# A change to a kernel

A Trainium2 kernel in raw Bass. Each change is traced through the code before it is run; then its result is given, and at the end why.

## The inputs

From the reference program:

~~~python
D_MODEL = 1024
BATCH = 1
SEQ = 1024
DEPTH = 2
DEC_BATCH = 8
DEC_SEQ = 16
PAST_LEN = 256
CHUNK = 64
Q_BLOCK = 128
EPS = 1e-6
HEAD_DIM = 64
N_GROUPS = 4
GROUP_WIDTH = D_MODEL // N_GROUPS
MIX_WIDTH = N_GROUPS * GROUP_WIDTH
N_HEADS = GROUP_WIDTH // HEAD_DIM
ROT_DIM = HEAD_DIM // 4
ROPE_THETA = 500000.0
A_BAND = 8 * CHUNK
REL_CLIP = 128
MLA_Q_LORA = 384
MLA_KV_LORA = 128
MLA_NOPE = 64
MLA_ROPE = 32
MLA_V = HEAD_DIM
IDX_HEADS = 8
IDX_DIM = 32
DSA_TOPK = 256
FORGET_BIAS = 3.0
PLE_DIM = 256
N_QK_GAINS = 8
IN_WIDTH = sum(n for _, n in IN_SPLITS)
kernel_name = 'hybrid_streaming_encoder_step'
_drawn_inputs = setup_inputs
def setup_inputs(seed: int = 0) -> dict:
    key = jax.random.key(seed)
    ks = iter(jax.random.split(key, 40))
    def nrm(shape, scale=1.0):
        return scale * jax.random.normal(next(ks), shape, jnp.float32)
    a_past = min(A_BAND, PAST_LEN)
    return {
        'x_prompt': nrm((BATCH, SEQ, D_MODEL)),
        'x_sample': nrm((DEC_BATCH, DEC_SEQ, D_MODEL)),
        'cache_a_k': nrm((DEPTH, DEC_BATCH, a_past, N_HEADS, HEAD_DIM)),
        'cache_a_v': nrm((DEPTH, DEC_BATCH, a_past, N_HEADS, HEAD_DIM)),
        'cache_b_ckv': nrm((DEPTH, DEC_BATCH, PAST_LEN, MLA_KV_LORA)),
        'cache_b_krope': nrm((DEPTH, DEC_BATCH, PAST_LEN, MLA_ROPE)),
        'cache_c_k': nrm((DEPTH, DEC_BATCH, PAST_LEN, HEAD_DIM)),
        'cache_c_v': nrm((DEPTH, DEC_BATCH, PAST_LEN, HEAD_DIM)),
        'cache_c_idx_k': nrm((DEPTH, DEC_BATCH, PAST_LEN, IDX_DIM)),
        'cache_d_k': nrm((DEPTH, DEC_BATCH, PAST_LEN, N_HEADS, HEAD_DIM)),
        'cache_d_v': nrm((DEPTH, DEC_BATCH, PAST_LEN, N_HEADS, HEAD_DIM)),
        'cache_d_logf': jax.nn.log_sigmoid(FORGET_BIAS + nrm((DEPTH, DEC_BATCH, PAST_LEN, N_HEADS))),
        'p_prompt': nrm((DEPTH, BATCH, SEQ, PLE_DIM)),
        'p_sample': nrm((DEPTH, DEC_BATCH, DEC_SEQ, PLE_DIM)),
        'g_in': 1.0 + nrm((DEPTH, D_MODEL), 0.1),
        'w_in': nrm((DEPTH, D_MODEL, IN_WIDTH), D_MODEL ** -0.5),
        'g_qk': 1.0 + nrm((DEPTH, N_QK_GAINS, HEAD_DIM), 0.1),
        'g_rope': 1.0 + nrm((DEPTH, 2, MLA_ROPE), 0.1),
        'a_rel_bias': nrm((DEPTH, N_HEADS, 2 * REL_CLIP + 1), 0.2),
        'b_g_cq': 1.0 + nrm((DEPTH, MLA_Q_LORA), 0.1),
        'b_w_uq': nrm((DEPTH, MLA_Q_LORA, N_HEADS * (MLA_NOPE + MLA_ROPE)), MLA_Q_LORA ** -0.5),
        'b_g_ckv': 1.0 + nrm((DEPTH, MLA_KV_LORA), 0.1),
        'b_w_ukv': nrm((DEPTH, MLA_KV_LORA, N_HEADS * (MLA_NOPE + MLA_V)), MLA_KV_LORA ** -0.5),
        'd_b_f': FORGET_BIAS + nrm((DEPTH, N_HEADS), 0.5),
        'w_out': nrm((DEPTH, MIX_WIDTH, D_MODEL), MIX_WIDTH ** -0.5),
        'g_ple': 1.0 + nrm((DEPTH, D_MODEL), 0.1),
        'w_ple_gate': nrm((DEPTH, D_MODEL, D_MODEL), D_MODEL ** -0.5),
        'w_ple_proj': nrm((DEPTH, PLE_DIM, D_MODEL), PLE_DIM ** -0.5),
    }
def setup_inputs(seed=0):
    import zlib
    import numpy as np
    out = dict(_drawn_inputs(seed))
    spreads = {}
    factors = {'cache_b_krope': 3.038, 'cache_d_logf': 4.502, 'a_rel_bias': 8.0, 'b_g_cq': 8.0}
    for name, (base, spread) in spreads.items():
        noise = np.random.default_rng([zlib.crc32(name.encode()), seed]).standard_normal(out[name].shape)
        drawn = base * np.exp(spread * noise) if base else spread * noise
        out[name] = jnp.asarray(drawn.astype(out[name].dtype))
    for name, factor in factors.items():
        out[name] = (out[name] * factor).astype(out[name].dtype)
    return out
~~~

## The kernel

This version passes the check below. Parts that the changes do not touch are left out, as marked.

~~~python
from contextlib import ExitStack
import concourse.bass as bass
from concourse import mybir
ALU = mybir.AluOpType
ACT = mybir.ActivationFunctionType
F32 = mybir.dt.float32
BF16 = mybir.dt.bfloat16
F32R = mybir.dt.float32r
AX = mybir.AxisListType
P = 128
DM = 1024
KC = DM // P
DEPTH = 2
NT = 9
TP = 8
# ... lines 16 to 20 left out
A, B, C, D = range(4)
# ... lines 22 to 355 left out
def count_uses(order):
    ordinal, kinds, pj, tb, ob = {}, {}, {}, {}, {}
    for key in order:
        st = key[0]
        kinds[st] = kinds.get(st, 0) + 1
        ordinal[key] = kinds[st]
# ... lines 362 to 365 left out
        if st in ("turn_m", "turn_x"):
# ... lines 367 to 375 left out
    return ordinal, pj, tb, ob
def count_dmas():
    past, states, n, m = {}, {}, [0, 0], 0
    for g, p in PACKED:
        n[p % 2] += {A: 3, B: 3, C: 5, D: 6}[g]
        past[g, p] = n[p % 2]
# ... lines 382 to 384 left out
    return past, states
def build(nc, ins, outs, scratch):
    with ExitStack() as ctx:
        def sb(name, shape, dt=F32):
            return ctx.enter_context(nc.sbuf_tensor(name, shape, dt))
# ... lines 390 to 396 left out
        ident = sb("ident", [P, P])
        ident_h = sb("ident_h", [P, P], BF16)
        tri = sb("tri", [P, P])
        mask_chunk = sb("mask_chunk", [P, P], BF16)
        mask_causal = sb("mask_causal", [P, P], BF16)
        mask_new = sb("mask_new", [P, NQ])
        pick = sb("pick", [P, 64])
        rope_b = sb("rope_b", [P, 2, NT, 32])
        rope_c = sb("rope_c", [P, 2, NT, 16])
        half = sb("half", [P, 16])
        g_in_c = sb("g_in_c", [P, KC])
        g_ple_c = sb("g_ple_c", [P, KC])
        g_cq_c = sb("g_cq_c", [P, 3])
        gains = sb("gains", [P, 8, HD])
        g_ckv = sb("g_ckv", [P, CKV])
        g_rope = sb("g_rope", [P, 2, RR])
        b_f = sb("b_f", [P, H])
        w_uq = sb("w_uq", [P, 3, 384])
        hold_a = sb("hold_a", [P, 1024])
        hold_b = sb("hold_b", [P, 1280])
        hold_c = sb("hold_c", [P, 1280])
        hold_d = w_uq[:, :, :].rearrange("p c n -> p (c n)")
        iw8 = sb("iw8", [P, IH])
        iw_rows = sb("iw_rows", [P, NB])
        iqt = sb("iqt", [P, 2, P])
        ikt8 = sb("ikt8", [P, P])
        w_ukv = sb("w_ukv", [P, 512])
        xn_t = sb("xn_t", [P, KC, NT * P])
        w_buf = sb("w_buf", [P, KC * sum(BUF_COLS)])
        ct = sb("ct", [P, H * 1024])
        band = ct[:, 0:H * BAND].rearrange("p (h n) -> p h n", h=H)
        hold = {A: hold_a, B: hold_b, C: hold_c, D: hold_d}
        HELD = {A: (2, 2, GW), B: (3, 3, GW), C: (2, 1, HD), D: (2, 2, GW)}
        def q_held(g):
            n = HELD[g][0]
            return hold[g][:, 0:n * P].rearrange("p (c n) -> p c n", c=n)
        def k_held(g):
# ... lines 434 to 445 left out
        def load_chunk(sp, l, ci, signal):
            col, w, buf = CHUNKS[ci]
            col2, cut = (C_GATE_COL, 64) if col == C_V_COL else (col + w // 2, w // 2)
            for c0, lo, hi in ((col, 0, cut), (col2, cut, w)):
                sp.dma_start(chunk_view(ci)[:, :, lo:hi], lay(ins["w_in"], l)[:, c0:c0 + hi - lo]
                             .rearrange("(c p) n -> p c n", p=P)).then_inc(signal, 16)
        w_out = xn_t[:, :, :].rearrange("p c n -> p (c n)")[:, 0:KC * DM].rearrange("p (c n) -> p c n", c=KC)
        w_gate = w_buf[:, 0:KC * DM].rearrange("p (c n) -> p c n", c=KC)
        w_ple = w_buf[:, KC * DM:(KC + 2) * DM].rearrange("p (c n) -> p c n", c=2)
        def load_gate(sp, l, j):
            sp.dma_start(w_gate[:, :, 512 * j:512 * j + 512], lay(ins["w_gate"], l)[:, 512 * j:512 * j + 512]
# ... lines 457 to 461 left out
        xs, mixd = scratch["xs"], scratch["mix"]
        def lay(ap, l):
            dims = " ".join(f"d{i}" for i in range(1, ap.ndim))
            names = dims.split()
            if len(names) == 1:
# ... lines 467 to 472 stand in the diff
        s_id = sem("ident_built")
        with nc.Block() as block:
            @block.sync
            def _(sp):
                for dst, src in ((tri, "tri"), (mask_new, "mask_new"), (pick, "pick")):
                    sp.dma_start(dst[:, :], ins[src]).then_inc(s_load, 16)
                sp.dma_start(rope_b[:, :, :, :], ins["rope_b"]).then_inc(s_load, 16)
                sp.dma_start(rope_c[:, :, :, :], ins["rope_c"]).then_inc(s_load, 16)
                sp.wait_ge(s_load, 5 * 16)
            @block.gpsimd
            def _(pool):
                counts = {}
                def own(s):
                    counts[s.name] = counts.get(s.name, 0) + 1
# ... lines 487 to 526 left out
        t_full, t_free = sem("t_full"), sem("t_free")
# ... lines 528 to 539 left out
        gated, mixed, mix_stored, state_stored = sem("gated"), sem("mixed"), sem("mix_stored"), sem("state_stored")
        forget_in, forget_ln, forget_out = sem("forget_in"), sem("forget_ln"), sem("forget_out")
        forget_wide = sem("forget_wide")
        past_loaded = [sem("past_loaded0"), sem("past_loaded1")]
# ... lines 544 to 550 left out
        mix_in = [sem(f"mix_in{i}") for i in range(2)]
        x_in, p_in = [sem(f"x_in{i}") for i in range(3)], [sem(f"p_in{i}") for i in range(3)]
        a_full, b_full, c_full = sem("out_full"), sem("gate_full"), sem("ple_full")
        x1_ready, sg_tanh, x2_ready, x2_stored = sem("x1_ready"), sem("sg_tanh"), sem("x2_ready"), sem("x2_stored")
# ... lines 555 to 568 left out
        ordinal, pj_use, t_use, o_use = count_uses(order)
        ending = tail()
        ordinal3, pj_use3, t_use3, o_use3 = count_uses(ending)
# ... lines 572 to 578 left out
        for layer in range(DEPTH):
            with ExitStack() as mem, nc.Block() as block:
# ... lines 581 to 588 left out
                def _(sp):
                    def load(t):
                        if t >= XS:
                            sp.wait_ge(x_normed, t - XS + 1)
                        sp.dma_start(xt[:, t % XS, :], layer_x(layer, t)).then_inc(x_loaded[t % XS], 16)
                    load(0)
                    sp.dma_start(g_in_c[:, :], lay(ins["g_in"], layer)).then_inc(g_loaded, 16)
# ... lines 596 to 603 left out
                    sp.dma_start(band, lay(ins["bias_p"], layer)).then_inc(band_loaded, 16)
                    for dst, src in ((g_ple_c, "g_ple"), (g_cq_c, "g_cq")):
                        sp.dma_start(dst[:, :], lay(ins[src], layer)).then_inc(vec_loaded, 16)
# ... lines 607 to 615 left out
                def _(pool):
# ... lines 617 to 620 left out
                    for t in range(NT):
                        pool.wait_ge(x_squared, t + 1)
                        pool.tensor_scalar(st1[:, NT + t:NT + t + 1], st1[:, t:t + 1], EPS, None,
# ... lines 624 to 626 left out
                        pool.tensor_tensor(st1[:, NT + t:NT + t + 1], st1[:, NT + t:NT + t + 1],
# ... lines 628 to 630 left out
                def _(act):
                    counts = {}
                    def own(s):
                        counts[s.name] = counts.get(s.name, 0) + 1
                        act.wait_ge(s, counts[s.name])
                    def square(t):
# ... lines 637 to 639 left out
                        act.activation(sqj[:, :], xt[:, t % XS, :], ACT.Square, scale=DM ** -0.5,
# ... lines 641 to 643 left out
                    for t in range(NT):
                        if t + 1 < NT:
# ... lines 646 to 648 left out
                        act.wait_ge(t_full, 2 * t + 1)
# ... lines 650 to 655 left out
                def _(dve):
                    counts = {}
                    def own(s):
                        counts[s.name] = counts.get(s.name, 0) + 1
                        dve.wait_ge(s, counts[s.name])
                    def second_half(t):
                        dve.wait_ge(t_full, 2 * t + 2)
# ... lines 663 to 667 left out
                    for t in range(NT):
                        dve.wait_ge(x_rstd, t + 1)
                        if t >= 2:
                            dve.wait_ge(t_full, 2 * (t - 1))
                        dve.tensor_scalar(xn[:, t % 2, :], xt[:, t % XS, :], st1[:, NT + t:NT + t + 1], None,
# ... lines 673 to 678 left out
                    second_half(NT - 1)
# ... lines 680 to 685 left out
                def _(pe):
                    for t in range(NT):
                        pe.wait_ge(x_normed, t + 1)
                        for j in range(2):
# ... lines 690 to 693 left out
                                m = nc.tensor.transpose(tb[:, j, k * P:(k + 1) * P],
                                                        xn[:, t % 2, c * P:(c + 1) * P], ident[:, :])
                            m.then_inc(t_full, 1)
            clear_sems(of_first)
            with ExitStack() as mem, nc.Block() as block:
                def s2(name, shape, dt=F32):
                    return mem.enter_context(nc.sbuf_tensor(f"{name}_{layer}", shape, dt))
                kt = s2("kt", [P, 4, 1024])
                vv = s2("vv", [P, TP + 1, GW])
                def v_slot(g, t):
                    return vv[:, (TP * GROUPS.index(g) + t) % (TP + 1), :]
                def nf(h):
                    return ct[:, 1024 * h:1024 * h + 1024] if h < 2 else kt[:, h, :]
                def mask_of(t):
                    if t == 2:
                        return mask2[:, :]
                    return ct[:, mask_at(t):mask_at(t) + keys_of(C, t) // 2].bitcast(BF16)
                qt = s2("qt", [P, 2, 4, P])
                z = s2("z", [P, 1028])
                sq = s2("sq", [P, 512])
                sq2 = s2("sq2", [P, GW])
                qk = s2("qk", [P, 512])
# ... lines 716 to 718 left out
                eg = s2("eg", [P, GW])
                gate = s2("gate", [P, 2, GW])
                mixt = s2("mixt", [P, 2, GW])
                probs = s2("probs", [P, 2, 1024])
                pt = s2("pt", [P, 2, 1024])
                kr = s2("kr", [P, 2, RR])
                acc = s2("acc", [P, 2, 1024])
                mask2 = s2("mask2", [P, 384], BF16)
                ikt = s2("ikt", [P, TP * P])
                iqs = s2("iqs", [P, IH, P])
                iw = s2("iw", [P, 2, IH])
                idxs = s2("idxs", [P, 2, 512])
                zi = idxs[:, 1, 0:296]
                ik4 = s2("ik4", [P, 4, ID])
                top8 = s2("top8", [P, 8])
                fl = s2("fl", [P, 7, H])
# ... lines 735 to 738 left out
                lf_t = s2("lf_t", [H, P])
                stats = s2("stats", [P, 24])
                rstd = s2("rstd", [P, 24])
                nmx = s2("nmx", [P, 2])
                sm = s2("sm", [P, 8])
                rs = s2("rs", [P, 4])
                rt = s2("rt", [P, 2, 5 * 32])
# ... lines 746 to 750 left out
                def _(sp):
                    def states(g, t):
                        def put(name, src, row=t):
                            sp.dma_start(lay(outs[name], layer)[row], src).then_inc(state_stored, 16)
                        n = ordinal["nmul", g, t]
                        sp.wait_ge(qk_ready, n)
                        if g in (B, C):
                            sp.wait_ge(roped, ordinal["rope", g, t])
# ... lines 759 to 768 left out
                        if g == D:
                            put("d_k", qk[:, 256:512])
                            put("d_v", v_dst(g, t))
                            sp.wait_ge(forget_out, ordinal["forget", t])
                            put("d_lf", fl[:, 5, :])
                    def side(g):
                        if g == C:
                            sp.wait_ge(idx_rows, NT)
                            sp.dma_start(scratch["iw"], iw8[:, :]).then_inc(side_written, 16)
                            sp.wait_ge(side_written, 16 * ordinal["side", g])
# ... lines 779 to 782 left out
                        if g == D:
# ... lines 784 to 786 left out
                            sp.wait_ge(side_written, 16 * ordinal["side", g])
                    load_chunk(sp, layer, INDEX_CHUNK, rest_loaded)
                    sp.dma_start(w_uq[:, :, :], lay(ins["w_uq"], layer).rearrange("(c p) n -> p c n", p=P)
                                 ).then_inc(rest_loaded, 16)
                    sp.dma_start(w_ukv[:, :], lay(ins["w_ukv"], layer)).then_inc(rest_loaded, 16)
                    for st, *a in order:
# ... lines 793 to 796 left out
                        elif st == "load_w":
# ... lines 798 to 800 left out
                            load_chunk(sp, layer, ci, w_loaded[buf])
                        elif st == "last":
                            sp.wait_ge(pj_full, len(pj_use))
                            sp.dma_start(w_out, lay(ins["w_out"], layer).rearrange("(c p) n -> p c n", p=P)
                                         ).then_inc(out_w, 16)
                            sp.dma_start(w_ple, lay(ins["w_ple"], layer).rearrange("(c p) n -> p c n", p=P)
                                         ).then_inc(ple_w, 16)
                        elif st == "irows":
                            (t,) = a
                            sp.wait_ge(pj_free, pj_use["iproj", t])
                            sp.dma_start(lay(outs["c_ik"], layer)[t], zi[:, 256:288]).then_inc(ik_stored, 16)
                        elif st == "y":
# ... lines 813 to 818 stand in the diff
                    sp.wait_ge(side_loaded, 16 * IH)
                @block.tensor
                def _(pe):
                    def turn_bank(key):
                        n = t_use[key]
# ... lines 824 to 832 left out
                    def turn(b, srcs, rows=P):
                        for j, src in enumerate(srcs):
                            m = nc.tensor.transpose(b[0:rows, j * P:j * P + P], src, ident[:, :])
                        m.then_inc(t_full, 1)
# ... lines 837 to 848 left out
                    def scores(g, t, h):
# ... lines 850 to 855 left out
                        lo, n = first_key_tile(g, t) * P, keys_of(g, t)
                        masked = g in (B, D) or g == C and not indexed(t)
                        for k0 in range(0, n, 512):
                            k1 = min(k0 + 512, n)
                            for i in mine:
                                if g == B:
                                    l, r = qt[0:96, t % 2, i, :], kt[0:96, i, lo + k0:lo + k1]
                                else:
                                    q0 = 64 * (i % 2)
                                    l = qt[q0:q0 + 64, t % 2, i // 2, :]
                                    r = kt[q0:q0 + 64, 0 if g == C else i // 2, lo + k0:lo + k1]
# ... lines 867 to 883 left out
                    def values(g, t, pair):
                        if pair == 0:
                            o_bank(("pv", g, t))
                        lo, nk = first_key_tile(g, t), keys_of(g, t) // P
                        pe.wait_ge(t_free, t_use["tp", g, t, 2 * pair + 1, -(-nk // 4) - 1])
                        for k in range(nk):
                            for i in range(2):
                                c0 = 0 if g == C else (2 * pair + i) * HD
                                m = nc.tensor.matmul(ob[64 * i:64 * i + 64, pair * P:(pair + 1) * P],
                                                     v_slot(g, lo + k)[:, c0:c0 + HD], pt[:, i, k * P:(k + 1) * P],
# ... lines 894 to 896 left out
                    def turn_back(g, t):
                        pe.wait_ge(o_copied, ordinal["back", g, t])
# ... lines 899 to 902 left out
                    for st, *a in order:
# ... lines 904 to 910 left out
                        elif st == "tlat":
                            (t,) = a
                            pe.wait_ge(qk_ready, ordinal["nmul", B, t])
# ... lines 914 to 927 left out
                        elif st == "tqk":
                            g, t = a
                            if g == C:
                                pe.wait_ge(roped, ordinal["rope", C, t])
                            else:
                                pe.wait_ge(qk_ready, ordinal["nmul", g, t])
# ... lines 934 to 945 left out
                        elif st in ("tq", "tk"):
                            g, t = a
                            pe.wait_ge(roped2, ordinal["rope2", t])
# ... lines 949 to 955 left out
                        elif st == "tcum":
                            (t,) = a
                            b = turn_bank(("tcum", t))
                            if t < 8:
                                pe.wait_ge(forget_wide, ordinal["widen", t])
# ... lines 961 to 963 left out
                                m.then_inc(t_full, 1)
                            else:
                                pe.wait_ge(forget_out, ordinal["forget", t])
                                nc.tensor.transpose(b[0:H, 0:P], fl[:, 6, :], ident[:, :]).then_inc(t_full, 1)
                        elif st == "isc":
# ... lines 969 to 972 left out
                            nc.tensor.matmul(turn_bank(("isc", t, i, j))[:, 0:k1 - k0],
                                             iqs[:, i, :].bitcast(F32R), ikt[:, k0:k1].bitcast(F32R),
                                             start=True, stop=True).then_inc(t_full, 1)
# ... lines 976 to 984 left out
                def _(act):
# ... lines 986 to 989 left out
                    def link(ins):
                        ins.then_inc(act_step, 1)
# ... lines 992 to 994 left out
                    def turned(key):
                        act.wait_ge(t_full, t_use[key])
# ... lines 997 to 1001 left out
                    def evac(g, t, i):
                        n = PROJECTED.index((g, t))
                        act.wait_ge(pj_full, pj_use["proj", g, t, i])
                        if n and i == 0:
                            pg, ptile = PROJECTED[n - 1]
                            act.wait_ge(gated, ordinal["gate", pg, ptile])
                            if pg in (B, C):
                                act.wait_ge(roped, ordinal["rope", pg, ptile])
                            act.wait_ge(state_stored, 16 * n_states[pg, ptile])
                            if pg == B:
                                act.wait_ge(stats2_in, ordinal["nsum2", ptile])
# ... lines 1013 to 1044 left out
                    for st, *a in order:
                        if st == "proj":
                            evac(*a)
                        elif st == "iproj":
                            (t,) = a
                            act.wait_ge(pj_full, pj_use["iproj", t])
                            if t > 2:
                                act.wait_ge(idx_added, index_no(min(t, TP), 0))
                            if t:
                                act.wait_ge(ik_stored, 16 * t)
                                act.wait_ge(idx_rows, t)
                                act.wait_ge(t_full, t_use["tix", t - 1, index_turns(t - 1) - 1])
# ... lines 1057 to 1117 left out
                        elif st == "forget":
                            (t,) = a
                            act.wait_ge(forget_in, ordinal["forget", t])
# ... lines 1121 to 1153 left out
                        elif st == "back":
                            act.wait_ge(pv_done, 4 * ordinal[("back", *a)])
# ... lines 1156 to 1176 left out
                def _(dve):
# ... lines 1178 to 1181 left out
                    def link(ins):
                        ins.then_inc(dve_step, 1)
# ... lines 1184 to 1196 left out
                    for st, *a in order:
# ... lines 1198 to 1204 left out
                        elif st == "nmul":
                            g, t = a
                            n = PROJECTED.index((g, t))
                            dve.wait_ge(rstd_out, ordinal["rstd", g, t])
# ... lines 1209 to 1242 left out
                        elif st == "nmul2":
                            (t,) = a
                            dve.wait_ge(rstd2_out, ordinal["rstd2", t])
# ... lines 1246 to 1263 left out
                        elif st == "forget":
# ... lines 1265 to 1273 left out
                            dve.wait_ge(forget_in, ordinal["forget", t])
                            dve.wait_ge(forget_ln, ordinal["forget", t])
# ... lines 1276 to 1303 left out
                        elif st == "sm":
# ... lines 1305 to 1311 left out
                            if g != B and h == 3:
                                dve.wait_ge(t_full, t_use["tp", g, t, 1, -(-n // 512) - 1])
# ... lines 1314 to 1324 left out
                        elif st == "y":
# ... lines 1326 to 1330 left out
                            if n > 1:
                                dve.wait_ge(mix_stored, 16 * (n - 1))
# ... lines 1333 to 1336 left out
                            dve.wait_ge(gated, ordinal["gate", g, t])
# ... lines 1338 to 1341 left out
                def _(pool):
# ... lines 1343 to 1346 left out
                    def link(ins):
                        ins.then_inc(pool_step, 1)
# ... lines 1349 to 1352 left out
                    def rotate(dst, x, n, w, table, t):
                        c = table[:, 0, t:t + 1, :].to_broadcast([P, n, w])
                        lo, hi = slice(0, w // 2), slice(w // 2, w)
# ... lines 1356 to 1368 left out
                    for st, *a in order:
                        if st == "rstd":
# ... lines 1371 to 1374 left out
                            else:
                                pool.wait_ge(stats_in, ordinal["nsum", g, t])
# ... lines 1377 to 1379 left out
                        elif st == "rstd2":
                            pool.wait_ge(stats2_in, ordinal["nsum2", a[0]])
                            inv_root(8, 20).then_inc(rstd2_out, 1)
                            own(rstd2_out)
                        elif st == "rope":
                            g, t = a
                            pool.wait_ge(qk_ready, ordinal["nmul", g, t])
# ... lines 1387 to 1394 left out
                        elif st == "irows":
                            (t,) = a
                            pool.wait_ge(pj_free, pj_use["iproj", t])
                            if t:
                                pool.wait_ge(t_full, t_use["tix", t - 1, index_turns(t - 1) - 1])
# ... lines 1400 to 1422 left out
                        elif st == "rope2":
                            (t,) = a
                            pool.wait_ge(normed2, ordinal["nmul2", t])
                            x = bq[:, :, 64:96]
                            link(rotate(x, x, H, RR, rope_b, t))
                            pool.wait_ge(roped, ordinal["rope", B, t])
# ... lines 1429 to 1432 left out
                            else:
                                def part(c, n, w):
                                    return ct[:, c:c + n * w].rearrange("p (n w) -> p n w", n=n)
# ... lines 1436 to 1441 left out
                        elif st == "widen":
                            (t,) = a
                            pool.wait_ge(forget_out, ordinal["forget", t])
                            pool.tensor_copy(lfw[:, :, :], fl[:, 6, :].unsqueeze(2)
                                             .to_broadcast([P, H, P])).then_inc(forget_wide, 1)
                            own(forget_wide)
            clear_sems(of_second)
# ... lines 1449 to 1462 stand in the diff
                q_diag = s3("q_diag", [P, 2, 3, 2, 64])
                acc8 = s3("acc8", [P, KEYS8])
                relu8 = s3("relu8", [P, 2, KEYS8])
                keys_now = s3("keys_now", [P, 2, GW])
                squares_now = s3("squares_now", [P, 2, GW])
                ot8 = s3("ot8", [P, 2, P])
                y8 = s3("y8", [P, GW])
                v_new = s3("v_new", [NQ, 2, 2, GW])
                v_lat = s3("v_lat", [P, 2, 4, GW])
                iq_diag = s3("iq_diag", [P, 2, 2, P])
                nlf = s3("nlf", [P, 2, KEYS8])
                bias_s = s3("bias_s", [P, KEYS8])
                zero_row = s3("zero_row", [P, KEYS8])
                wsel = s3("wsel", [P, 2, 64])
                top3 = s3("top3", [P, 8])
                stats3 = s3("stats3", [P, 4])
                rstd3 = s3("rstd3", [P, 4])
                nmx3 = s3("nmx3", [P, 2])
                sm3 = s3("sm3", [P, 2])
                rs3 = s3("rs3", [P, 1])
                out_half, gate_half = sc[:, 0, 0:512], sc[:, 0, 512:1024]
                scores_s, ple_half = sc[:, 1, 0:512], sc[:, 1, 512:1024]
# ... lines 1485 to 1491 stand in the diff
                    return past(p, 1536, 512).rearrange("p (b n) -> p b n", b=2)
                def ik_past(p):
                    return past(p, 1024, 512).rearrange("p (b n) -> p b n", b=2)
                def v_past(g, p, b2, blk):
                    k = 2 * b2 + blk
                    if g == B:
                        return v_lat[:, p % 2, k, :]
                    return past(p, 512 + k * P, P) if g == C else past(p, 1024 + k * GW, GW)
# ... lines 1500 to 1512 stand in the diff
                            sp.dma_start(dst, src).then_inc(past_loaded[p % 2], 16)
                        n = nth(g, p)
# ... lines 1515 to 1521 stand in the diff
                                get(nlf[64 * b2:64 * b2 + 64, p % 2, PAST:KEYS8],
                                    scratch["lf"].rearrange("h q (b k) -> b (h q) k", b=NB)[2 * p + b2])
                        for b2 in range(2):
                            b = 2 * p + b2
                            for j in range(2 if g == C else 1):
                                w = 64 if g == C else GW
                                get(v_new[:, p % 2, b2, w * j:w * (j + 1)], v_held(g)[b * NQ:(b + 1) * NQ, 0:w])
                    sp.dma_start(bias_s[:, :], lay(ins["bias_s"], layer)).then_inc(bias_loaded, 16)
                    for st, *a in ending:
                        if st == "load":
                            load(*a)
                        elif st == "load_pack":
                            load_pack(*a)
                        elif st == "load_gate":
                            load_gate(sp, layer, *a)
                        elif st == "store":
                            (t,) = a
                            sp.wait_ge(x2_ready, 2 * t + 2)
                            sp.dma_start(xs[bass.ds(layer + 1, 1), :, :, :].rearrange("a t p n -> (a t) p n")[t],
                                         xi[:, t % 3, :]).then_inc(x2_stored, 16)
                    sp.wait_ge(x2_stored, 16 * NT)
                @block.tensor
                def _(pe):
                    def turn_bank(key):
                        n = t_use3[key]
                        if n > 2:
                            pe.wait_ge(t_free, n - 2)
                        return tb[:, (n - 1) % 2, :]
                    def turn(b, srcs):
                        for j, src in enumerate(srcs):
                            m = nc.tensor.transpose(b[:, j * P:j * P + P], src, ident[:, :])
                        m.then_inc(t_full, 1)
# ... lines 1554 to 1556 left out
                    def product(bank, lhs, w, nk, j, lo=0, hi=None):
                        for k in range(lo, hi or nk):
# ... lines 1559 to 1561 left out
                    for st, *a in ending:
                        if st == "turn_m":
                            (t,) = a
                            if t < TP:
                                pe.wait_ge(mix_in[t % 2], 16 * (t // 2 + 1))
                            else:
                                pe.wait_ge(mixed, 4)
                            src = mi[:, t % 2, :] if t < TP else mi8[:, :]
                            for j in range(2):
                                turn(turn_bank(("turn_m", t, j)), [src[:, k * P:(k + 1) * P] for k in range(4 * j, 4 * j + 4)])
                        elif st == "turn_x":
                            (t,) = a
                            pe.wait_ge(xn_ready, t + 1)
                            for j in range(2):
                                turn(turn_bank(("turn_x", t, j)), [xn3[:, k * P:(k + 1) * P] for k in range(4 * j, 4 * j + 4)])
                        elif st == "out0":
# ... lines 1578 to 1580 left out
                            if j == 0:
                                pe.wait_ge(t_free, t_use3["turn_m", t, 1])
# ... lines 1583 to 1596 left out
                        elif st == "gate0":
# ... lines 1598 to 1600 left out
                            if j == 0:
                                pe.wait_ge(t_free, t_use3["turn_x", t, 1])
# ... lines 1603 to 1607 left out
                        elif st == "pj_past":
                            p, b2, blk = a
                            if (b2, blk) == (0, 0):
                                pe.wait_ge(past_loaded[p % 2], 16 * past_dmas[B, p])
# ... lines 1612 to 1621 left out
                        elif st == "isc8":
                            p, b2 = a
                            if b2 == 0:
                                pe.wait_ge(row_max, nth(C, p))
                                pe.wait_ge(past_loaded[p % 2], 16 * past_dmas[C, p])
# ... lines 1627 to 1647 left out
                        elif st == "sc8":
# ... lines 1649 to 1653 left out
                            pe.wait_ge(past_loaded[p % 2], 16 * past_dmas[g, p])
                            if g == B:
                                pe.wait_ge(t_free, t_use3["t_past", p, 1, 1])
# ... lines 1657 to 1669 left out
                        elif st == "tp8":
# ... lines 1671 to 1677 left out
                            m.then_inc(t_full, 1)
                        elif st == "pv8":
                            g, p = a
                            o_bank(("pv8", g, p))
                            pe.wait_ge(t_free, t_use3["tp8", g, p])
# ... lines 1683 to 1698 left out
                def _(act):
# ... lines 1700 to 1705 left out
                    def turned(key):
                        act.wait_ge(t_full, t_use3[key])
# ... lines 1708 to 1781 left out
                def _(pool):
# ... lines 1783 to 1786 left out
                    def link(ins):
                        ins.then_inc(pool_step, 1)
# ... lines 1789 to 1791 left out
                    for st, *a in ending:
                        if st == "out" and a[1] == 1:
                            t = a[0]
                            pool.wait_ge(x_squared, t + 1)
                            link(pool.tensor_scalar(st3[:, NT + t:NT + t + 1], st3[:, t:t + 1], EPS, None, ALU.add))
                            pool.tensor_tensor(st3[:, NT + t:NT + t + 1], st3[:, NT + t:NT + t + 1],
# ... lines 1798 to 1844 left out
                def _(dve):
                    counts = {}
                    def own(s):
                        counts[s.name] = counts.get(s.name, 0) + 1
                        dve.wait_ge(s, counts[s.name])
                    def link(ins):
                        ins.then_inc(dve_step, 1)
# ... lines 1852 to 1856 left out
                            link(dve.max(top3[:, :], x))
                            if r == rounds - 1 and rest:
                                link(dve.memset(top3[:, rest:8], TAKEN))
                            link(dve.match_replace(x, top3[:, :], x, TAKEN))
                    link(dve.memset(zero_row[:, :], 0.0))
                    for st, *a in ending:
                        if st == "out":
                            t, j = a
                            x1 = xi[:, t % 3, 512 * j:512 * j + 512]
                            if j == 0:
                                dve.wait_ge(x_in[t % 3], 16 * (t // 3 + 1))
                            dve.wait_ge(a_full, 2 * t + j + 1)
                            dve.tensor_tensor(x1, x1, out_half, ALU.add).then_inc(x1_ready, 1)
                            own(x1_ready)
                            if j == 1:
                                if t:
                                    dve.wait_ge(t_full, t_use3["turn_x", t - 1, 1])
                                dve.scalar_tensor_tensor(out=xn3[:, :], in0=xi[:, t % 3, :], scalar=1.0 / DM,
                                                         in1=xi[:, t % 3, :], op0=ALU.mult, op1=ALU.mult,
                                                         accum_out=st3[:, t:t + 1]).then_inc(x_squared, 1)
                                own(x_squared)
                        elif st == "xn":
                            (t,) = a
                            dve.wait_ge(x_rstd, t + 1)
                            dve.tensor_scalar(xn3[:, :], xi[:, t % 3, :], st3[:, NT + t:NT + t + 1], None,
                                              ALU.mult).then_inc(xn_ready, 1)
                            own(xn_ready)
                        elif st == "gate3":
                            t, j = a
                            s, x = sg[:, 512 * j:512 * j + 512], xi[:, t % 3, 512 * j:512 * j + 512]
                            dve.wait_ge(c_full, 2 * t + j + 1)
                            dve.wait_ge(sg_tanh, 2 * t + j + 1)
                            link(dve.scalar_tensor_tensor(out=s, in0=s, scalar=1.0, in1=ple_half,
                                                          op0=ALU.add, op1=ALU.mult))
                            dve.scalar_tensor_tensor(out=x, in0=s, scalar=0.5, in1=x, op0=ALU.mult,
                                                     op1=ALU.add).then_inc(x2_ready, 1)
                            own(x2_ready)
# ... lines 1894 to 1905 left out
                        elif st == "sm8":
                            g, p = a
                            n = nth(g, p)
                            if g == D:
                                dve.wait_ge(past_loaded[p % 2], 16 * past_dmas[D, p])
# ... lines 1911 to 1934 left out
                        elif st == "pv8":
                            g, p = a
                            dve.wait_ge(pv_done, nth(g, p) + 1)
                            if p == 0 and g:
                                dve.wait_ge(t_full, t_use3["y8", g - 1])
# ... lines 1940 to 1947 left out
                        elif st == "y8":
                            (g,) = a
                            dve.wait_ge(t_free, t_use3["y8", g])
# ... lines 1951 to 1968 left out
def kernel(**inputs):
# ... lines 1970 to 2003 left out
    past = {
# ... lines 2005 to 2011 left out
    ins = {
# ... lines 2013 to 2028 left out
    ins = {k: np.ascontiguousarray(v) for k, v in ins.items()}
# ... lines 2030 to 2035 left out
    scratch = {"xs": dout["xs"],
               "mix": nc.dram_tensor("mix_scratch", (NT, P, DM), F32, kind="Internal").ap(),
# ... lines 2038 to 2051 left out
~~~

## The check

Each version is built for the chip and then run in the instruction-level simulator with its race detector on. The run must end, and the outputs must be finite and agree with the reference within bounds. A version can fail by a data race, a semaphore race, a deadlock, NaN or inf, wrong values, a read of memory that it has not written, or a refusal by the build. The simulator fills memory that was never written with NaN and refuses most reads of bytes that still belong to an earlier tile.

## Change 1, to the kernel above

~~~diff
--- before.py
+++ after.py
@@ -467,6 +467,8 @@
                 return ap[bass.ds(l, 1), :].rearrange("a b -> (a b)")
             idx = (bass.ds(l, 1),) + (slice(None),) * (ap.ndim - 1)
             return ap[idx].rearrange(f"a {dims} -> (a {names[0]}) {' '.join(names[1:])}")
+        def past_slot(p):
+            return ct[:, 2048 * (p % 2):2048 * (p % 2) + 2048]
         def layer_x(l, t):
             return (xs[l] if l else ins["x0"])[t]
         s_load = sem("const_loaded")
@@ -813,6 +815,13 @@
                             g, t = a
                             sp.wait_ge(mixed, ordinal["y", g, t])
                             sp.dma_start(mixd[t, :, g * GW:(g + 1) * GW], mixt[:, t % 2, :]).then_inc(mix_stored, 16)
+                            if (g, t) == (C, 0):
+                                sp.dma_start(past_slot(0)[:, 0:2048], lay(ins["a_past"], layer)[0]
+                                             ).then_inc(past_loaded[0], 16)
+                                sp.dma_start(kt[:, 3, :], layer_x(layer, 0)).then_inc(x_in[0], 16)
+                            if g == C and t in (1, 2):
+                                sp.wait_ge(mix_stored, 16 * (ordinal["y", g, t] - 1))
+                                sp.dma_start(kt[:, t, :], mixd[t - 1]).then_inc(mix_in[t - 1], 16)
                     sp.wait_ge(mix_stored, 16 * len(STEPS))
                     sp.wait_ge(state_stored, 16 * n_states[PROJECTED[-1]])
                     sp.wait_ge(ik_stored, 16 * NT)
@@ -1449,14 +1458,14 @@
             with ExitStack() as mem, nc.Block() as block:
                 def s3(name, shape, dt=F32):
                     return mem.enter_context(nc.sbuf_tensor(f"{name}_{layer}", shape, dt))
+                sg = s3("sg", [P, DM])
                 mi = s3("mi", [P, 2, DM])
+                xi = s3("xi", [P, 3, DM])
                 mi8 = s3("mi8", [P, DM])
-                xi = s3("xi", [P, 3, DM])
                 p_t = s3("p_t", [P, 3, 2, P])
                 mi_t = s3("mi_t", [P, KC, P])
                 xn3 = s3("xn3", [P, DM])
                 xn3_t = s3("xn3_t", [P, KC, P])
-                sg = s3("sg", [P, DM])
                 st3 = s3("st3", [P, 2 * NT])
                 probs8 = s3("probs8", [P, 2, KEYS8])
                 pt8 = s3("pt8", [P, 2, 3 * P])
@@ -1485,7 +1494,7 @@
                 def nth(g, p):
                     return g * PACKS + p
                 def past(p, lo, n):
-                    return ct[:, 2048 * (p % 2) + lo:2048 * (p % 2) + lo + n]
+                    return past_slot(p)[:, lo:lo + n]
                 def kt_past(p, c):
                     return past(p, 512 * c, 512).rearrange("p (b n) -> p b n", b=2)
                 def ckv_past(p):
@@ -1500,13 +1509,13 @@
                 @block.sync
                 def _(sp):
                     def load(t):
-                        if t < TP:
-                            if t >= 2:
-                                sp.wait_ge(t_full, t_use3["turn_m", t - 2, 1])
+                        if 2 <= t < TP:
+                            sp.wait_ge(t_full, t_use3["turn_m", t - 2, 1])
                             sp.dma_start(mi[:, t % 2, :], mixd[t]).then_inc(mix_in[t % 2], 16)
                         if t >= 3:
                             sp.wait_ge(x2_stored, 16 * (t - 2))
-                        sp.dma_start(xi[:, t % 3, :], layer_x(layer, t)).then_inc(x_in[t % 3], 16)
+                        if t:
+                            sp.dma_start(xi[:, t % 3, :], layer_x(layer, t)).then_inc(x_in[t % 3], 16)
                         sp.dma_start(p_t[:, t % 3, :, :], lay(ins["p_t"], layer)[t]).then_inc(p_in[t % 3], 16)
                     def load_pack(g, p):
                         def get(dst, src):
@@ -1515,7 +1524,8 @@
                         if n >= 2:
                             sp.wait_ge(pv_done, n - 1)
                         lo, w = {A: (0, 2048), B: (1024, 1024), C: (0, 1536), D: (0, 2048)}[g]
-                        get(past(p, lo, w), lay(ins["abcd"[g] + "_past"], layer)[p])
+                        if n:
+                            get(past(p, lo, w), lay(ins["abcd"[g] + "_past"], layer)[p])
                         if g == D:
                             get(nlf[:, p % 2, 0:PAST], lay(ins["d_lf"], layer)[p])
                             for b2 in range(2):
~~~

### Trace

1. The hunks in order.
- Hunk 1 adds `past_slot(p)`, a view of `ct[:, 2048*(p%2) : +2048]`.
- Hunk 2 adds DMAs to the second block's sync queue, under "y". At (C,0): `a_past[0]` into `ct[:, 0:2048]` on `past_loaded[0]`, and `layer_x(layer, 0)` into `kt[:, 3, :]` on `x_in[0]`. At (C,1) and (C,2): a wait on `mix_stored`, then `mixd[t-1]` into `kt[:, t, :]` on `mix_in[t-1]`.
- Hunk 3 reorders the third block's allocations to `sg`, `mi`, `xi`, `mi8`.
- Hunk 4 routes `past` through `past_slot`.
- Hunk 5 drops the loads of `mi` for t = 0, 1 and of `xi` for t = 0.
- Hunk 6 drops the past load for n = 0, which is pack (A,0).

2. Hunks 1 and 4. `past_slot(p)[:, lo:lo+n]` names columns `2048*(p%2)+lo` onward, identical to the old expression. `ct` is allocated through `sb`, so it lives across all blocks under one name.

3. Address arithmetic of hunk 3, in fp32 columns from the block's first allocation. Second block: `kt` [P,4,1024] is first, so `kt[:,h,:]` spans 1024h to 1024h+1024. Third block: `sg` 0–1024, `mi[:,0]` 1024–2048, `mi[:,1]` 2048–3072, `xi[:,0]` 3072–4096. So `kt[:,1]` lines up with `mi[:,0]`, `kt[:,2]` with `mi[:,1]`, `kt[:,3]` with `xi[:,0]`. The change intends the data to survive the deallocation of `kt`. The set of tensors is unchanged, so space does not grow.

4. Operand legality. All new transfers are fp32 DRAM to fp32 SBUF over 128 partitions, issued from SP. `layer_x(layer,0)` and `mixd[t-1]` are [P,1024] and match `kt[:,h,:]`. The `a_past` entry matches the 2048 width that `{A: (0, 2048)}` gave it. None casts or touches PSUM, so the build has no ground for refusal in these lines.

5. Semaphore counts. The third block waits `mix_in[t % 2] >= 16*(t//2+1)`. For t=0 this is `mix_in[0]` at 16, given by the (C,1) DMA. For t=1 it is `mix_in[1]` at 16, given by (C,2). For t=2 it is 32 after `load(2)`, and for t=7 `mix_in[1]` reaches 16+3·16 = 64 = 16·4. `x_in[0]`: 16 at t=0 from hunk 2, 32 at t=3, 48 at t=6. `past_loaded[0]`: `count_dmas` gives A 3 DMAs; now one comes from the second block and two `v_new` loads from the third, total 48. The totals agree. `clear_sems(of_second)` sits between the blocks; which semaphores `of_second` holds is left out. If it held these, the waits would hang or the clear would race. `past_loaded` is declared between second-block semaphores, and the printed lines do not settle its group.

6. Are the early DMAs complete at the block's end? The sync queue's closing waits are `mix_stored`, `state_stored`, `ik_stored` and `side_loaded`. None names `x_in[0]`, `mix_in` or `past_loaded[0]`. The consumers in the third block do wait on those semaphores before reading, which orders the reads if the counts survive step 5.

7. Is `mixd[t-1]` complete when read? At (C,1) let k = `ordinal["y", C, 1]`. The queue has just issued store k, then waits `mix_stored >= 16*(k-1)`. The Trainium skill, "DMA: Bandwidth & Descriptors", warns that two DMAs in flight on one semaphore can fill such a count early: increments of store k can stand in for missing ones of store k-1. Here store k is in flight on the same semaphore. The threshold 16(k-1) is a multiple that increments from store k could help meet. The existing DVE wait `dve.wait_ge(mix_stored, 16 * (n - 1))` comes before the write that releases `mixed`; the definition of `n` there is left out. If `n` is the ordinal of the current "y", DVE has already seen 16(k-1) before store k can be issued, all earlier stores have landed, and the new wait is met without ambiguity. The guard `if n > 1` fits a one-based ordinal: at n=2 it waits for 16, the first store, with the second not yet issued. That reading closes the suspicion through the chain DVE wait, `mixed`, SP wait.

8. Does `mixd[0]` hold all four groups? It does only if C is the last group in `GROUPS`. That list is left out. The allocation `hold_d = w_uq` and `nf(h)` using `ct` and `kt[:, h]` for D are consistent with D running before C, but the order itself is not printed.

9. Overwrites in the second block. At (C,0) the DMA writes `ct[:, 0:2048]` and `kt[:,3]`, ordered only behind `mixed`. Group C scores read `kt[..., 0, ...]`, so `kt[:,1..3]` are not C's keys. They serve B, A, D keys and `nf(2)`, `nf(3)`. If C is last, those readers finish before their own "y", which precedes y(C,0) on DVE. `mask_of(t)` lives in `ct` at `mask_at(t)`, which is left out. Masks for t = 3..7 need (512+640+768+896+1024)/2 = 1920 columns if `keys_of(C,t)` is 128(t+1), which fits above column 2048; the placement is not shown. No printed line proves a race here.

10. Who writes `mi[:,0]` under that name before its first read? The first read is "turn_m" at t=0: `src = mi[:, t % 2, :]`, transposed on PE after `mix_in[0] >= 16`. The only printed writer of `mi` is the DMA in `load`, now under `if 2 <= t < TP`, and `load(2)` first waits `t_full` for `turn_m` of t=0. So no instruction writes `mi[:,0]` before PE reads it. The bytes were last written as `kt_{layer}`, a tensor freed when the second block's `mem` closed. `mi_{layer}` is a new `sbuf_tensor`. The simulator refuses most reads of bytes that still belong to an earlier tile, and this read is exactly that.

11. The same holds twice more: bytes written as `kt` are read under a new name. `mi[:,1]` is read by `turn_m` at t=1 with its bytes written as `kt[:,2]`. `xi[:,0]` is read by `dve.tensor_tensor(x1, x1, out_half, ALU.add)` at t=0, with its bytes written as `kt[:,3]`; `load(3)` is its first writer and waits `x2_stored >= 16`. If the addresses of step 3 did not line up, these reads would still meet unwritten or foreign bytes.

12. Hunk 6. The read of `past(0, ...)` for (A,0) goes through `ct`, written under the same name by hunk 2, and PE waits `past_loaded[0] >= 16 * past_dmas[g, p]`, 48 here. The removed `get` carried no wait of its own, since `pv_done` is awaited only for n ≥ 2. This part is sound on the printed lines.

13. Weighing. The possible faults in the second block (the `mix_stored` wait, the `ct` overwrite, the clear) would be met earlier, but each depends on lines left out, and step 7 closes the first on the likeliest reading. The read of `mi[:,0]` by `turn_m` at t=0 of layer 0 follows from printed lines and occurs on every schedule. The forecast is a refused read of memory that still belongs to `kt`.

Verdict before the run: it reads memory that it has not written, or goes out of bounds (chance of passing: 7 in 100).

### Result

The version read memory that it had not written, or went out of bounds.

~~~text
RuntimeError: Attempt to read data for sbuf tensor xi_0 (id: 70) accessed memory that's potentially conflicting with
  - kt_0 (line 702, 
~~~

## Trying a fix

Step 11 found it: `xi_0` is refused over `kt_0`, line 702, as `x_in[0]` filled `kt[:, 3, :]`; the message is cut there. The repair here gives prefetched `mi` and `xi` columns one owner across blocks: an outer tensor viewed by both, `vv` and `y8` keeping its size neutral.

~~~diff
--- before.py
+++ after.py
@@ -425,4 +425,5 @@
         w_buf = sb("w_buf", [P, KC * sum(BUF_COLS)])
         ct = sb("ct", [P, H * 1024])
+        carry = sb("carry", [P, 6 * DM + GW])
         band = ct[:, 0:H * BAND].rearrange("p (h n) -> p h n", h=H)
         hold = {A: hold_a, B: hold_b, C: hold_c, D: hold_d}
@@ -701,6 +702,6 @@
                 def s2(name, shape, dt=F32):
                     return mem.enter_context(nc.sbuf_tensor(f"{name}_{layer}", shape, dt))
-                kt = s2("kt", [P, 4, 1024])
-                vv = s2("vv", [P, TP + 1, GW])
+                kt = carry[:, 0:4 * DM].rearrange("p (c n) -> p c n", c=4)
+                vv = carry[:, 4 * DM:6 * DM + GW].rearrange("p (c n) -> p c n", c=TP + 1)
                 def v_slot(g, t):
                     return vv[:, (TP * GROUPS.index(g) + t) % (TP + 1), :]
@@ -1459,7 +1460,7 @@
                 def s3(name, shape, dt=F32):
                     return mem.enter_context(nc.sbuf_tensor(f"{name}_{layer}", shape, dt))
-                sg = s3("sg", [P, DM])
-                mi = s3("mi", [P, 2, DM])
-                xi = s3("xi", [P, 3, DM])
+                sg = carry[:, 0:DM]
+                mi = carry[:, DM:3 * DM].rearrange("p (c n) -> p c n", c=2)
+                xi = carry[:, 3 * DM:6 * DM].rearrange("p (c n) -> p c n", c=3)
                 mi8 = s3("mi8", [P, DM])
                 p_t = s3("p_t", [P, 3, 2, P])
@@ -1476,5 +1477,5 @@
                 squares_now = s3("squares_now", [P, 2, GW])
                 ot8 = s3("ot8", [P, 2, P])
-                y8 = s3("y8", [P, GW])
+                y8 = carry[:, 6 * DM:6 * DM + GW]
                 v_new = s3("v_new", [NQ, 2, 2, GW])
                 v_lat = s3("v_lat", [P, 2, 4, GW])
~~~

The early DMAs and their readers now name the same bytes of `carry`, so no freed tensor owns them. Its 6400 columns equal `kt` plus `vv` in the second block and `sg`, `mi`, `xi` plus `y8` in the third, so those totals stay. The first block gains 6400 columns and likely has room. The remaining risks are left-out uses that need a tensor handle, and an ordering fault between the early DMAs and earlier readers that the refusal hid. Chance of passing: 80 in 100.

The patched version passed the check.

The run confirms that one owner for the prefetched columns ends the refusal and that no second fault shows; it was not run on a chip. With the patch the reads no longer depend on where a freed tensor lay. If the addresses coincided before, the transfers and reads do the same as in change 1, and the patch only quiets the check. Every prefetch is kept. The `a_past` DMA is an exception to the try's sentence on `carry`: it fills `ct`, which already outlived both blocks. It gives up 6400 columns held through the first block, whose room was a guess. Moving `y8` and covering `mi` were not tested alone.

## Why change 1 failed

The rule comes from the check: most reads, under a new tensor, of bytes that still belong to an earlier one are refused. Before the change `load(0)` wrote `mi[:, 0, :]` and `xi[:, 0, :]` under their own names, and `load(1)` wrote `mi[:, 1, :]`.

Likely only the checker objects: if the addresses coincide exactly, `x_in[0]` orders the read after the data; the allocator is not printed, and a chip was not run.

The trace in hindsight. Steps 10 and 11 decided it; step 11 names the reported pair. Step 13 ranked another read first: "The read of `mi[:,0]` by `turn_m`". Step 10's "this read is exactly that" is unconfirmed, as is step 11's "The same holds" for `mi[:,1]`: `turn_m` at t=0 comes before the add, which waits on `a_full`, yet `mi_0` went unreported, and why is not shown.

Step 11 is false in "`load(3)` is its first writer": the in-place add at t=0 writes `x1` first.

Steps 5, 7, 8 and 9 rested on left-out lines; the patched version leaves those DMAs and waits unchanged, so its pass likely settles them, for the simulator only. Step 3 assumed the allocator's placement.

To carry over. When a load is hoisted into an earlier block of a raw Bass kernel, check that its destination tensor is still allocated at the read and is read through that same tensor, whatever view of it is named; list every such first read, on every engine.
